# A change to a kernel

A Trainium2 kernel in Tile. Each change is traced through the code before it is run; then its result is given, and at the end why.

## The inputs

From the reference program:

~~~python
D_MODEL = 1024
BATCH = 1
SEQ = 2048
DEPTH = 1
CHUNK = 64
MEM_LEN = 256
FOX_HEADS = 8
FOX_HEAD_DIM = 64
FOX_WIDTH = FOX_HEADS * FOX_HEAD_DIM
POOL_WIDTH = D_MODEL - FOX_WIDTH
POOL_WINDOWS = (2, 4, 8, 16)
POOL_GROUPS = len(POOL_WINDOWS)
POOL_GROUP_DIM = POOL_WIDTH // POOL_GROUPS
IN_COLS = 3 * FOX_WIDTH + POOL_WIDTH + FOX_HEADS
MEM_HEADS = 4
MEM_HEAD_DIM = 128
MEM_WIDTH = MEM_HEADS * MEM_HEAD_DIM
D_FF = ((-(-8 * D_MODEL // 3) + 255) // 256) * 256
Q_BLOCK = 128
EPS = 1e-6
kernel_name = "fox_pool_hybrid_encoder"
_drawn_inputs = setup_inputs
def setup_inputs(seed: int = 0) -> dict:
    key = jax.random.key(seed)
    ks = jax.random.split(key, 24)
    f32 = jnp.float32
    D = D_MODEL
    def nrm(k, shape, fan_in):
        return jax.random.normal(k, shape, f32) * (fan_in ** -0.5)
    def gain(k, shape):
        return 1.0 + 0.05 * jax.random.normal(k, shape, f32)
    return {
        "x": jax.random.normal(ks[0], (BATCH, SEQ, D), f32),
        "mem": jax.random.normal(ks[1], (BATCH, MEM_LEN, D), f32),
        "g_mix": gain(ks[2], (DEPTH, D)),
        "w_in": nrm(ks[3], (DEPTH, D, IN_COLS), D),
        "b_forget": 3.0 + 0.5 * jax.random.normal(ks[4], (DEPTH, FOX_HEADS), f32),
        "g_q_fox": gain(ks[5], (DEPTH, FOX_HEAD_DIM)),
        "g_k_fox": gain(ks[6], (DEPTH, FOX_HEAD_DIM)),
        "w_pool": nrm(ks[7], (DEPTH, POOL_GROUPS, POOL_GROUP_DIM, POOL_GROUP_DIM), POOL_GROUP_DIM),
        "pool_scale": gain(ks[8], (DEPTH, POOL_WIDTH)),
        "w_out": nrm(ks[9], (DEPTH, D, D), D),
        "g_mem_q": gain(ks[10], (DEPTH, D)),
        "g_mem_kv": gain(ks[11], (DEPTH, D)),
        "w_mem_q": nrm(ks[12], (DEPTH, D, MEM_WIDTH), D),
        "w_mem_kv": nrm(ks[13], (DEPTH, D, 2 * MEM_WIDTH), D),
        "g_q_mem": gain(ks[14], (DEPTH, MEM_HEAD_DIM)),
        "g_k_mem": gain(ks[15], (DEPTH, MEM_HEAD_DIM)),
        "w_mem_out": nrm(ks[16], (DEPTH, MEM_WIDTH, D), MEM_WIDTH),
        "g_ffn": gain(ks[17], (DEPTH, D)),
        "w_gate_up": nrm(ks[18], (DEPTH, D, 2 * D_FF), D),
        "w_down": nrm(ks[19], (DEPTH, D_FF, D), D_FF),
    }
def setup_inputs(seed=0):
    import zlib
    import numpy as np
    out = dict(_drawn_inputs(seed))
    spreads = {}
    factors = {'g_q_fox': 6.075,
     'g_k_fox': 5.966,
     'g_mem_q': 8.0,
     'g_mem_kv': 8.0,
     'g_q_mem': 8.0,
     'g_k_mem': 8.0,
     'g_ffn': 8.0}
    for name, (base, spread) in spreads.items():
        noise = np.random.default_rng([zlib.crc32(name.encode()), seed]).standard_normal(out[name].shape)
        drawn = base * np.exp(spread * noise) if base else spread * noise
        out[name] = __import__('jax').numpy.asarray(drawn.astype(out[name].dtype))
    for name, factor in factors.items():
        out[name] = (out[name] * factor).astype(out[name].dtype)
    return out
~~~

## The kernel

This version passes the check below. Parts that the changes do not touch are left out, as marked.

~~~python
from contextlib import ExitStack
import concourse.bass as bass
import concourse.tile as tile
from concourse import mybir
from concourse.masks import make_identity
from concourse._compat import with_exitstack
F32 = mybir.dt.float32
F32R = mybir.dt.float32r
AF = mybir.ActivationFunctionType
ALU = mybir.AluOpType
AX = mybir.AxisListType
PSUM = bass.MemoryType.PSUM
DRAM = bass.MemoryType.DRAM
P = 128
S = 2048
D = 1024
KD = D // P
NT = S // P
H = 8
# ... lines 20 to 23 left out
MEM = 256
MH = 4
MW = MH * P
# ... lines 27 to 29 left out
BIG = 3.0e38
# ... lines 31 to 33 left out
def block_kernel(ctx: ExitStack, tc: tile.TileContext, x, xT, memT, cols, rows, w_qkvf, w_p, w_pool, w_out,
# ... lines 35 to 38 left out
    act, dve, pool, pe, sp = nc.scalar, nc.vector, nc.gpsimd, nc.tensor, nc.sync
    def opened(stack, name, bufs=1, **kw):
        return stack.enter_context(tc.tile_pool(name=name, bufs=bufs, reuse_waits="tile", **kw))
    def f(ap):
        return ap.bitcast(F32)
    def sub_hi(lo, src, hi, eng=None):
        (eng or dve).tensor_tensor(out=lo, in0=src, in1=f(hi), op=ALU.subtract)
    def mm3(ps, st, mv, first, last, goes_on=False):
        (sh, sl), (mh, ml) = st, mv
        pe.matmul(ps, lhsT=sh, rhs=mh, start=first, stop=False, skip_group_check=goes_on)
        pe.matmul(ps, lhsT=sh, rhs=ml, start=False, stop=False, skip_group_check=goes_on)
        pe.matmul(ps, lhsT=sl, rhs=mh, start=False, stop=last, skip_group_check=goes_on)
    def rsqrt(outp, ms, inv_n=None):
        if inv_n is not None:
            pool.tensor_scalar(out=ms, in0=ms, scalar1=inv_n, scalar2=EPS, op0=ALU.mult, op1=ALU.add)
        else:
            pool.tensor_scalar(out=ms, in0=ms, scalar1=EPS, scalar2=None, op0=ALU.add)
        n = ms.shape[-1]
        pool.tensor_tensor(out=outp, in0=ms, in1=mhalf[:, :n], op=ALU.pow)
    cst = opened(ctx, "cst")
    dr = opened(ctx, "dr", space=DRAM)
# ... lines 60 to 90 left out
    h1d = [dr.tile([P, D], F32, name=f"h1d{n}") for n in range(NT)]
    h2d = [dr.tile([P, D], F32, name=f"h2d{n}") for n in range(NT)]
    xTk = xT.rearrange("(k p) t -> p k t", p=P)
    B = 256
# ... lines 95 to 114 left out
        tiles = []
# ... lines 116 to 120 left out
    def x_split(tiles, part=None, qs=range(4)):
        for q in qs:
# ... lines 123 to 130 left out
            m, lo = xsl.take(F32R)
# ... lines 132 to 140 left out
        act.activation(hi, raw, AF.Copy, scale=gain)
        dve.scalar_tensor_tensor(out=lo, in0=raw, scalar=gain, in1=f(hi), op0=ALU.mult, op1=ALU.subtract)
    def split(hi, lo, raw, gain=None, eng=None):
        if gain is None:
            act.copy(hi, raw)
            sub_hi(lo, raw, hi, eng)
        else:
            split_gain(hi, lo, raw, gain)
# ... lines 149 to 153 left out
    with ExitStack() as c0:
# ... lines 155 to 164 left out
        def token_rstd(ssp, outp):
            ms = xp.tile([P, 2], F32, tag="ms", name="ms", bufs=2)
# ... lines 167 to 181 left out
        def split_kv(k):
            t_ = slab(k % 3, dt=F32R)
            hi, lo = t_[:, :2 * MW], t_[:, 2 * MW:]
# ... lines 185 to 203 left out
        for k in range(KD):
# ... lines 205 to 210 left out
            for m in range(2):
                ms_ = slice(m * P, (m + 1) * P)
                for a in range(2):
                    as_ = slice(a * MW, (a + 1) * MW)
# ... lines 215 to 231 left out
        mvh, mvl = (t_.rearrange("p (m c) -> p m c", m=2) for t_ in mkv[2:])
        mks, msk = ([zp.tile([P, MH, P], F32, tag="st", name="mks", bufs=4) for _ in range(2)] for _ in range(2))
# ... lines 234 to 239 left out
        def mem_key_norms():
            for m in range(2):
                act.activation(msk[m][:], mks[m][:], AF.Square)
                ms = zp.tile([P, MH], F32, tag="mkms", name="mkms", bufs=2)
# ... lines 244 to 257 left out
        with ExitStack() as c1:
            zpp = opened(xstack, "zpp", space=PSUM)
            def project(i, j, hs, ls, ns, k_outer=False):
                zps = {n: zpp.tile([P, ZB], F32, tag="z", name="zps", bufs=4) for n in ns}
                ts = slice(j * P, (j + 1) * P)
# ... lines 263 to 277 left out
            def normed_heads(i, z):
# ... lines 279 to 288 left out
                ms = zp.tile([P, 2 * H], F32, tag="zms", name="zms", bufs=2)
# ... lines 290 to 304 left out
            def to_heads(i, zr, qs):
                for q in qs:
                    st = zp.tile([P, 4, P], F32, tag="st", name="st", bufs=4)
# ... lines 308 to 323 left out
                w_raw[k] = zp.tile([P, 4, P], F32, tag="st", name="wpr", bufs=4)[:].rearrange("p a c -> p (a c)")
# ... lines 325 to 393 left out
    with xstack:
        wq_ = opened(xstack, "wo_pool", side="right")
        pt = opened(xstack, "pt", side="right")
        def load_split(pl, src, name, eng=None):
            hi = pl.tile([P, 512], F32R, name=name + "h")
            lo = pl.tile([P, 512], F32R, name=name + "l")
            raw = zp.tile([P, 4, P], F32, tag="st", name="wr", bufs=4)
# ... lines 401 to 458 left out
        def out_pool(b, poh, pol):
            for j in range(2):
                i = 2 * b + j
                ts = slice(j * P, (j + 1) * P)
                xr = pt.tile([P, D], F32, tag="xr", name="xr", bufs=4)
                sp.dma_start(xr[:], x[i * P:(i + 1) * P, :])
                for a in range(2):
                    ps = tpp.tile([P, 512], F32, tag="tp", name="oo", bufs=3)
# ... lines 467 to 469 left out
                    as_ = slice(a * 512, (a + 1) * 512)
# ... lines 471 to 502 left out
        with in_order():
            prev, mxs, pos, cum = None, {}, {}, cumulated()
            for n in range(NB + 2):
# ... lines 506 to 528 left out
                if n == NB:
                    lstack.close()
                    hp = opened(hps, "hp")
# ... lines 532 to 545 left out
    def load_cat(i):
        c = hp.tile([P, NT, P], F32R, tag="v", name="v", bufs=2)
        cats[i] = c[:, :NG], c[:, NG:2 * NG], f(c[:, 2 * NG:3 * NG])
        sp.dma_start(cats[i][2], catT[i // 4][:, i % 4 * P:(i % 4 + 1) * P].rearrange("(k p) t -> p k t", p=P))
    def split_cat(i):
        hi, lo, raw = cats[i]
        dve.tensor_copy(hi, raw)
        sub_hi(lo, raw, hi)
    with ExitStack() as c0:
# ... lines 555 to 560 left out
        def later(n, fn):
            due.append([n, fn])
        def tick():
            for e_ in due:
                e_[0] -= 1
            for e_ in [e_ for e_ in due if e_[0] <= 0]:
                due.remove(e_)
                e_[1]()
        def score_items(unit):
# ... lines 570 to 574 left out
            for q in range(4):
# ... lines 576 to 578 left out
                unit["rows"].append(s)
                cm = hp.tile([P, 512], F32, tag="cm", name="cm", bufs=3)
                w_ = (q + 1) * P
                pool.affine_select(out=cm[:, :w_], in_=cb[:, 512 * b:512 * b + w_], pattern=[[-1, w_]],
                                   compare_op=ALU.is_ge, fill=BIG, base=q * P, channel_multiplier=1)
                mx = tpool.tile([P, 5], F32, tag="mx", name="mx", bufs=8)
                for c in range(b + 1):
                    w = min(512, n - 512 * c)
                    wn = max(256, w)
                    cs = slice(512 * c, 512 * c + w)
                    ps = sps.tile([P, 512], F32, tag="s", name="sps", bufs=3)
                    for a, kk in enumerate((kh, kl)):
                        pe.matmul(ps[:, :wn], lhsT=qs[:, i * P:(i + 1) * P], rhs=kk[:, 512 * c:512 * c + wn],
                                  start=(a == 0), stop=(a == 1))
                    dve.tensor_tensor_reduce(out=s[:, cs], in0=ps[:, :w], in1=(cm[:, :w] if c == b else cb[:, cs]),
                                             scale=1.0, scalar=BIG, op0=ALU.add, op1=ALU.min, accum_out=mx[:, c:c + 1])
                    if c == b:
# ... lines 596 to 599 left out
                        def expo(s=s, l=l, q=q, ng=ng, n=n, g=0):
                            w2 = min(1024, n - 1024 * g)
                            sl = slice(1024 * g, 1024 * g + w2)
                            act.activation(s[:, sl], s[:, sl], AF.Exp, bias=ng, scale=-1.0, accum_out=l[:, q, g:g + 1])
# ... lines 604 to 608 left out
        def inverse(unit):
# ... lines 610 to 612 left out
            pool.tensor_tensor(out=li[:], in0=l[:, :, 0], in1=l[:, :, 1], op=ALU.add)
            dve.reciprocal(li[:], li[:])
            sp.dma_start(ld[4 * h + b], li[:])
            later(BACK, lambda: inverse_back(unit))
        def inverse_back(unit):
            h, b = unit["u"]
            unit["lb"] = lbs = tpool.tile([DH, 512], F32, tag="lbs", name="lbs", bufs=3)
            sp.dma_start(lbs[:], ld[4 * h + b].rearrange("t q -> (t q)").partition_broadcast(DH))
        def finish(unit, acc):
            h, b = unit["u"]
            fo = tpool.tile([DH, 512], F32, tag="fo", name="fo", bufs=3)
            act.copy(fo[:], acc[DH:, :])
            dve.tensor_tensor(out=fo[:], in0=acc[:DH, :], in1=fo[:], op=ALU.add)
            later(SCALE, lambda: scale(unit, fo))
        def scale(unit, fo):
# ... lines 628 to 632 left out
        def value_items(unit):
# ... lines 634 to 639 left out
            def weighted(j, qa, ph, pl):
                for pm in (ph, pl):
                    state["n"] += 1
                    pe.matmul(acc[:, qa * P:], lhsT=v[:, j, :], rhs=pm[:, qa * P:], start=state["n"] == 1,
                              stop=state["n"] == 2 * nk)
            def step(flush=False):
                for e_ in list(wait):
                    e_[0] -= 1
                    if e_[0] < 0 or flush:
                        wait.remove(e_)
                        weighted(*e_[1])
            for j in range(nk):
# ... lines 652 to 658 left out
                if qa < q0:
                    for t_ in (ph, pl):
                        pool.memset(f(t_[:, qa * P:q0 * P]), 0.0)
                sl = slice(q0 * P, 512)
                nchunk[0] += 1
                lag = LAG
                if nchunk[0] % SHARE == 0 and 0 < j < nk - 4 and not (h == H - 1 and b >= 2):
                    lag += 2
                    pf = tpool.tile([P, 512], F32, tag="pf", name="pf", bufs=2)
                    act.copy(pf[:], tp[:])
                    pool.tensor_tensor(out=ph[:], in0=pf[:], in1=ones[:, 0:1].to_broadcast([P, 512]), op=ALU.mult)
                    sub_hi(pl[:], pf[:], ph[:], pool)
                else:
                    act.copy(ph[:, sl], tp[:, sl])
                    sub_hi(pl[:, sl], tp[:, sl], ph[:, sl])
                wait.append([lag, (j, qa, ph, pl)])
# ... lines 675 to 681 left out
        units = [dict(u=(h, b)) for h in range(H) for b in range(NT // 4)]
        def halves(pl):
            t_ = [slab(n, pl, F32R) for n in range(4)]
            return [(t_[n // 4][:, n % 4 * 512:(n % 4 + 1) * 512], t_[2 + n // 4][:, n % 4 * 512:(n % 4 + 1) * 512])
                        for n in range(8)]
        def load_w_of():
            parts = halves(hpa)
            for n, (hi, lo) in enumerate(parts):
                wof[n // 2, n % 2] = hi, lo
                def load(n=n, hi=hi, lo=lo):
                    g, a = n // 2, n % 2
                    raw = spool.tile([P, 512], F32, tag="s0", name="wofr", bufs=4)
                    sp.dma_start(raw[:], w_out[g * P:(g + 1) * P, a * 512:(a + 1) * 512])
                    later(14, lambda: split(hi, lo, raw[:], eng=pool))
                later(14 + 4 * n, load)
        def load_w_q():
            parts = halves(hpb)
            for c in range(4):
                raw = spool.tile([P, 1024], F32, tag="s1", name="wqr", bufs=4)
                sp.dma_start(raw[:].rearrange("p (k c) -> p k c", k=2),
                             w_mem_q[c * 2 * P:(c + 1) * 2 * P, :].rearrange("(k p) c -> p k c", p=P))
                for n in range(2 * c, 2 * c + 2):
                    wq[n] = hi, lo = parts[n]
                    job = lambda hi=hi, lo=lo, n=n, v=raw[:, n % 2 * 512:(n % 2 + 1) * 512]: \
                          split(hi, lo, v, g_mem_q[:, n:n + 1])
                    if n < 4:
                        later(6 + 4 * n, job)
                    else:
                        rest.append(job)
        def all_scores():
            for un in units:
# ... lines 713 to 717 left out
                elif h + 1 == H and b == 2:
# ... lines 719 to 745 left out
    def turn(bank, src, n, hi, lo, gain=None):
        for q in range(0, n, 4):
            tp = bank()
            for e_ in range(4):
                pe.transpose(tp[:, e_], src[:, q + e_], ident[:])
            if gain is None:
                act.copy(hi(q), tp[:])
                sub_hi(lo(q), tp[:], hi(q))
            else:
                act.activation(hi(q), tp[:], AF.Copy, scale=gain)
                dve.scalar_tensor_tensor(out=lo(q), in0=tp[:], scalar=gain, in1=f(hi(q)), op0=ALU.mult,
                                         op1=ALU.subtract)
    FT = 512
    hTd = [dr.tile([KD, P, FT], F32, name=f"hTd{n}") for n in range(S // FT)]
    actd = [[dr.tile([P, FT], F32, name=f"act{t}b{n}") for n in range(S // FT)] for t in range(NF)]
    SLABS = ("x11", "x12", "s2", "s1")
    NK = NF // 2
    wsum = [{f"t{n}": dr.tile([P, FT], F32, name=f"wt{n}k{k}") for n in range(1, 5)} for k in range(NK)]
    act_sum = [[{f"s{n}": dr.tile([P, FT], F32, name=f"as{n}k{k}p{p_}") for n in range(1, 5)} for k in range(NK)]
               for p_ in range(2)]
    late_d = {op: [dr.tile([P, FT], F32, name=f"{op}d{j}") for j in range(4)] for op in ("s3", "s4")}
    ops = {}
    def slab_op(op):
        n = SLABS.index(op)
        hi, lo = (slab(2 * (n % 2) + c, (hpa, hpb)[n // 2], F32R) for c in range(2))
        ops[op] = [(hi[:, j * FT:(j + 1) * FT], lo[:, j * FT:(j + 1) * FT]) for j in range(4)]
    def token_ops(ps_, j, raw, names, eng=dve):
        x11, x12, x21, x22 = raw
        for n, x_ in enumerate(raw):
            sp.dma_start(x_, hTd[2 * ps_ + n // 2][j + 4 * (n % 2)])
        tt = lambda o, p_, q_, op, e_=dve: e_.tensor_tensor(out=o, in0=p_, in1=q_, op=op)
        def put(nm, v):
            if nm in names:
                split(*ops[nm][j], v)
            elif nm in late_d:
                pool.dma_start(late_d[nm][j][:], v)
        put("x11", x11)
        put("x12", x12)
        put("x22", x22)
        tt(x22, x21, x22, ALU.add)
        tt(x21, x11, x21, ALU.subtract, eng)
        yield
        tt(x11, x22, x11, ALU.subtract)
        put("s2", x11)
        put("s1", x22)
        put("s3", x21)
        tt(x12, x12, x11, ALU.subtract, eng)
        put("s4", x12)
        yield
    LATE = 4
    def turn_normed(i, q, hn, tp, st):
        for e_ in range(4):
            pe.transpose(tp[:, e_], hn[:, e_ * P:(e_ + 1) * P], ident[:])
        dve.tensor_tensor(out=st[:], in0=tp[:], in1=gffn[:, q:q + 4].unsqueeze(2).to_broadcast([P, 4, P]), op=ALU.mult)
        pool.dma_start(hTd[i // 4][q:q + 4, :, i % 4 * P:(i % 4 + 1) * P].rearrange("k p t -> p k t"), st[:])
    def raw_in_v(j):
        v = hp.tile([P, 4, FT], F32, tag="v", name="xraw", bufs=2)
        return [v[:, n] for n in range(4)]
    places = []
    def word_pair():
        if not places:
            places.extend(range(8))
        t_ = pair_place(places.pop(0))
        return t_[:, 0], t_[:, 1]
    def weights_raw(t, pl, tag):
        raw = pl.tile([P, KD, 2, P], F32, tag=tag, name="graw", bufs=2 if tag == "v" else 1)
        sp.dma_start(raw[:], w_gu[t].rearrange("p (k a c) -> p k a c", k=KD, a=2))
        return raw
    def weight_ops(raw):
        b = {(kh, a): raw[:, 4 * kh:4 * kh + 4, a] for kh in range(2) for a in range(2)}
        quad = lambda v: v.rearrange("p (k c) -> p k c", k=4)
        sum_ = lambda n: quad(hp.tile([P, FT], F32, tag="cm", name=n, bufs=3)[:])
        w = {}
        def put(nm, v):
            w[nm] = hi, lo = word_pair()
            split(quad(hi), quad(lo), v)
        sub = lambda o, p_, q_: dve.tensor_tensor(out=o, in0=p_, in1=q_, op=ALU.subtract)
        put("b11", b[0, 0])
        put("b21", b[1, 0])
        t1 = sum_("t1")
        sub(t1, b[0, 1], b[0, 0])
        t2 = sum_("t2")
        sub(t2, b[1, 1], t1)
        put("t2", t2)
        put("t1", t1)
        sub(b[0, 1], b[1, 1], b[0, 1])
        put("t3", b[0, 1])
        sub(b[1, 0], b[1, 0], t2)
        put("t4", b[1, 0])
        put("b22", b[1, 1])
        return w
    wwp = opened(hps, "wwp")
    wdp = opened(hps, "wdp")
    last_pair = []
    def pair_place(n):
        return (last_pair[0] if n == 7 else wwp).tile([P, 2, 512], F32R, tag=f"ww{n}", name=f"ww{n}", bufs=1)
    with ExitStack() as c0:
        ptp = opened(c0, "ptp")
        h1p = opened(c0, "h1p")
        w4 = opened(c0, "w4")
# ... lines 846 to 852 stand in the diff
        def load_tile(i):
            h1s[i] = h1t(i)
            for c in (i, i + 1):
                if c < NT and c not in cats:
                    load_cat(c)
                    split_cat(c)
        def out_fox(i, a):
            h1, (hi, lo, _) = h1s[i], cats[i]
            ps = bigp.tile([P, 512], F32, tag="mm", name="mmps", bufs=2)
            for g in range(NG):
# ... lines 863 to 868 stand in the diff
            junk = ptp.tile([P, D], F32, tag="pm", name="junk", bufs=2)
            ms = tk.tile([P, 1], F32, tag="hms", name="hms", bufs=2)
            act.activation(junk[:], h1[:], AF.Square, scale=1.0 / 32.0, accum_out=ms[:])
            r = tk.tile([P, 1], F32, tag="hr", name="hr", bufs=3)
            rsqrt(r[:], ms[:])
            hT = wdp.tile([P, 2, KD, P], F32R, tag="wd", name="hT", bufs=1)
            hTh, hTl = hT[:, 0], hT[:, 1]
            transposed(h1[:].rearrange("p (k d) -> p k d", k=KD), KD, lambda q: hTh[:, q:q + 4],
                       lambda q: hTl[:, q:q + 4])
            return r, hTh, hTl
        def query_norm(r, hTh, hTl):
            ps = bigp.tile([P, 512], F32, tag="mm", name="mmps", bufs=2)
            for k in range(KD):
                mm3(ps[:], (hTh[:, k], hTl[:, k]), wq[k], k == 0, k == KD - 1)
            mq = hp.tile([P, MH, P], F32, tag="cm", name="mq", bufs=3)
            act.activation(mq[:].rearrange("p h d -> p (h d)"), ps[:], AF.Copy, scale=r[:])
            sq = hp.tile([P, MH, P], F32, tag="cm", name="mqsq", bufs=3)
            act.activation(sq[:], mq[:], AF.Square)
            ms4 = tk.tile([P, MH], F32, tag="ms4", name="ms4", bufs=2)
            dve.tensor_reduce(out=ms4[:], in_=sq[:], axis=AX.X, op=ALU.add)
            r4 = tk.tile([P, MH], F32, tag="r4", name="r4", bufs=2)
            rsqrt(r4[:], ms4[:], 1.0 / P)
            pool.tensor_tensor(out=mq[:], in0=mq[:], in1=r4[:].unsqueeze(2).to_broadcast([P, MH, P]), op=ALU.mult)
            return mq
        def query_t(mq):
            mqt = pair_place(4)[:].rearrange("p a (h t) -> p a h t", h=MH)
            mqh, mql = mqt[:, 0], mqt[:, 1]
            transposed(mq[:], MH, lambda q: mqh, lambda q: mql, gqm[:])
            return mqh, mql
        def softmax(mqh, mql):
            sc = bigp.tile([P, MH, MEM], F32, tag="sc", name="scps", bufs=1)
            for h in range(MH):
                mm3(sc[:, h], (mqh[:, h], mql[:, h]), (mkh[:, h], mkl[:, h]), True, True)
            ng = tk.tile([P, MH], F32, tag="ng4", name="ng4", bufs=2)
            dve.tensor_reduce(out=ng[:], in_=sc[:], axis=AX.X, op=ALU.max, negate=True)
            pm = ptp.tile([P, MH, MEM], F32, tag="pm", name="pm", bufs=2)
            l4 = tk.tile([P, MH], F32, tag="l4", name="l4", bufs=2)
            for h in range(MH):
                act.activation(pm[:, h], sc[:, h], AF.Exp, bias=ng[:, h:h + 1], scale=1.0, accum_out=l4[:, h:h + 1])
            dve.reciprocal(l4[:], l4[:])
            pool.tensor_tensor(out=pm[:], in0=pm[:], in1=l4[:].unsqueeze(2).to_broadcast([P, MH, MEM]), op=ALU.mult)
            return pm
        def weights_tm(pm, pTh, pTl, j):
            ts = slice(j * P, (j + 1) * P)
# ... lines 913 to 949 stand in the diff
            for q in range(0, KD, 4):
                turn_normed(i, q, hn[:, q * P:(q + 4) * P], bigp.tile([P, 4, P], F32, tag="tp", name="tp2", bufs=2),
                            hp.tile([P, 4, P], F32, tag="cm", name="hst", bufs=3))
        def token_steps():
            for j in range(4):
                yield from token_ops(0, j, raw_in_v(j), SLABS)
        todo = token_steps()
        tokens = lambda n: [next(todo, None) for _ in range(n)]
        with in_order(EN.SP):
            qd, mqd, qtd, pmd, pts, mod = {}, {}, {}, {}, {}, {}
            for n in range(2):
                load_tile(n)
                for a in range(2):
                    out_fox(n, a)
            qd[0] = query(h1s[0])
# ... lines 965 to 976 stand in the diff
                    load_tile(i)
                    if not ahead:
                        for a in range(2):
                            out_fox(i, a)
                if n < 2:
# ... lines 982 to 996 stand in the diff
                if n == NT:
                    head_raw = weights_raw(0, wdp, "wd")
                if n >= NT - 1:
                    tokens(1)
                i = n - 1
                if 0 <= i < NT:
                    pmd[i] = softmax(*qtd.pop(i))
                i = n - 2
                if 0 <= i < NT:
                    if i % 2 == 0:
                        pts[i // 2] = [ptp.tile([P, MH, 2, B], F32R, tag=t, name=t, bufs=1) for t in ("pTh", "pTl")]
# ... lines 1008 to 1041 stand in the diff
        last_pair.append(fb)
        temp = lambda n: fb.tile([P, FT], F32, tag="t", name=n, bufs=14)[:]
        bank = lambda n: fps.tile([P, FT], F32, tag=f"bk{n}", name=f"bk{n}", bufs=1)[:]
        OPS = ("x11", "x12", "s2", "s1", "s3", "s4", "x22")
        def late_ops():
            for op in ("s4", "s3", "x22"):
                ops[op] = [tuple(fb.tile([P, FT], F32R, tag=f"{op}{c}{j}", name=f"{op}{c}{j}", bufs=1)[:]
                                 for c in "hl") for j in range(4)]
        def load_late(op):
            late_raw[op] = [temp("xr") for _ in range(4)]
            for j in range(4):
                sp.dma_start(late_raw[op][j], hTd[1][j + 4] if op == "x22" else late_d[op][j][:])
        def put_late(op):
            for j in range(4):
                split(*ops[op][j], late_raw[op][j])
        late_raw = {}
        def late_tile(i):
            halves = [temp("h2") for _ in range(2)]
            ms = fb.tile([P, 2], F32, tag="fms", name="fms", bufs=2)
            for a, hv in enumerate(halves):
                sp.dma_start(hv, h2d[i][:, a * FT:(a + 1) * FT])
                act.activation(bank(6 + a), hv, AF.Square, scale=1.0 / 32.0, accum_out=ms[:, a:a + 1])
            pool.tensor_tensor(out=ms[:, 0:1], in0=ms[:, 0:1], in1=ms[:, 1:2], op=ALU.add)
            r = fb.tile([P, 1], F32, tag="fr", name="fr", bufs=2)
            rsqrt(r[:], ms[:, 0:1])
            for hv in halves:
                act.activation(hv, hv, AF.Copy, scale=r[:])
            def turn_(a):
                turn_normed(i, 4 * a, halves[a], bank(6 + a).rearrange("p (k t) -> p k t", k=4),
                            fb.tile([P, 4, P], F32, tag="hst", name="hst", bufs=1))
            return turn_
        def down_sums(k):
            raw = down_raw.pop(k)
            b11, b12, b21, b22 = (raw[:, n] for n in range(4))
            sub = lambda o, p_, q_: pool.tensor_tensor(out=o, in0=p_, in1=q_, op=ALU.subtract)
            t3 = temp("t3")
            sub(t3, b22, b12)
            sub(b12, b12, b11)
            sub(b22, b22, b12)
            sub(b21, b21, b22)
            for nm, v in (("t3", t3), ("t1", b12), ("t2", b22), ("t4", b21)):
                pool.dma_start(wsum[k][nm][:], v)
        down_raw = {}
        def load_down(k):
            down_raw[k] = raw = wdp.tile([P, 4, FT], F32, tag="wd", name="wdr", bufs=1)
            for c in range(2):
                sp.dma_start(raw[:, 2 * c:2 * c + 2],
                             w_down[:, (2 * k + c) * P:(2 * k + c + 1) * P, :].rearrange("a p c -> p a c"))
        def act_sums(ps_, k, blocks, names):
            to = lambda nm: act_sum[ps_][k][nm]
            for nm in names:
                p_, q_, op = dict(s3=("a11", "a21", ALU.subtract), s1=("a21", "a22", ALU.add),
                                  s2=("s1", "a11", ALU.subtract), s4=("a12", "s2", ALU.subtract))[nm]
                blocks[nm] = temp(nm)
                pool.tensor_tensor(out=blocks[nm], in0=blocks[p_], in1=blocks[q_], op=op)
                pool.dma_start(to(nm)[:], blocks[nm])
        def product(ps, wop, xop, first):
            for j in range(4):
                cs = slice(j * P, (j + 1) * P)
                mm3(ps, (wop[0][:, cs], wop[1][:, cs]), ops_now[xop][j], first and j == 0, j == 3, not first)
        def gate_up(ps_, between, follow, head, turned=0):
            prev = None
            blocks = {}
            for t in range(NF + 1):
                cur = None
                if t < NF:
                    for job in between.get((t, 0), ()):
                        job()
                    w = head if t == 0 and head else weight_ops(weights_raw(t, hp, "v"))
                    for job in between.get((t, 1), ()):
                        job()
                    a, b, c = (bank(3 * ((t + turned) % 2) + n) for n in range(3))
                    cur = dict(t=t, w=w, a=a, b=b)
                    product(a, w["b11"], "x11", True)
                    s1 = temp("s1")
                    act.copy(s1, a)
                    for job in between.get((t, 2), ()):
                        job()
                else:
                    next(follow)
                if prev:
                    k, odd = divmod(prev["t"], 2)
                    product(prev["a"], prev["w"]["t4"], "x22", False)
                    g1 = temp("g1")
                    act.activation(g1, prev["a"], AF.Silu)
                    dve.tensor_tensor(out=prev["s3"], in0=prev["s3"], in1=g1, op=ALU.mult)
                    blocks["a22" if odd else "a21"] = prev["s3"]
                    pool.dma_start(actd[prev["t"]][2 * ps_ + 1][:], prev["s3"])
                    if odd:
                        act_sums(ps_, k, blocks, ("s1", "s2"))
                if cur:
                    product(c, w["b21"], "x12", True)
                    dve.tensor_tensor(out=s1, in0=c, in1=s1, op=ALU.add)
                    act.activation(s1, s1, AF.Silu)
                    cur["s1"] = s1
                else:
                    next(follow)
                if prev:
                    product(prev["b"], prev["w"]["b22"], "s4", False)
                    dve.tensor_tensor(out=prev["s2"], in0=prev["b"], in1=prev["s2"], op=ALU.add)
                    dve.tensor_tensor(out=prev["s2"], in0=prev["s2"], in1=prev["s1"], op=ALU.mult)
                    blocks["a12" if odd else "a11"] = prev["s2"]
                    pool.dma_start(actd[prev["t"]][2 * ps_][:], prev["s2"])
                    act_sums(ps_, k, blocks, ("s4",) if odd else ("s3",))
                if cur:
                    product(a, w["t2"], "s2", False)
                    cur["s2"] = temp("s2")
                    act.copy(cur["s2"], a)
                    for job in between.get((t, 3), ()):
                        job()
                    product(b, w["t1"], "s1", True)
                    product(a, w["t3"], "s3", False)
                    cur["s3"] = temp("s3")
                    act.copy(cur["s3"], a)
                    dve.tensor_tensor(out=cur["s3"], in0=b, in1=cur["s3"], op=ALU.add)
                prev = cur
        def down(ps_, between):
            X, Y = ((0, 1, 2, 6), (3, 4, 5, 7))[::1 if ps_ == 0 else -1]
            wd = lambda a, odd: lambda k: w_down[a, (2 * k + odd) * P:(2 * k + odd + 1) * P, :]
            ad = lambda half, odd: lambda k: actd[2 * k + odd][2 * ps_ + half][:]
            ws = lambda nm: lambda k: wsum[k][nm][:]
            as_ = lambda nm: lambda k: act_sum[ps_][k][nm][:]
            products = ((ad(0, 0), wd(0, 0), X, True, "11"), (ad(0, 1), wd(0, 1), Y, True, "11"),
                        (as_("s2"), ws("t2"), X, False, "12"), (as_("s1"), ws("t1"), Y, True, "22"),
                        (as_("s3"), ws("t3"), X, False, "22"), (as_("s4"), wd(1, 1), Y, False, "12"),
                        (ad(1, 1), ws("t4"), X, False, "21"))
            outs = {}
            step, raw = 0, None
            for n, (xs, wsrc, banks, begins, to) in enumerate(products):
                ps = [bank(m) for m in banks] if begins else held[banks]
                if begins:
                    held = {**(held if n else {}), banks: ps}
                last = n == len(products) - 1
                place = lambda j: (slice((4 * (2 * ps_ + int(to[0]) - 1) + j) * P, (4 * (2 * ps_ + int(to[0]) - 1) + j + 1) * P),
                                   slice((int(to[1]) - 1) * FT, int(to[1]) * FT))
                def part(j, k, x, w):
                    mm3(ps[j], (x[0][:, j * P:(j + 1) * P], x[1][:, j * P:(j + 1) * P]), w,
                        begins and k == 0, k == NK - 1, not begins)
                def residual(j):
                    o = temp("o")
                    rows_, cs = place(j)
                    sp.dma_start(o, h2d[rows_.start // P][:, cs])
                    return o
                def take(j, fresh):
                    o = outs[to][j]
                    dve.tensor_tensor(out=o, in0=ps[j], in1=o, op=ALU.add)
                    if not fresh or to == "21":
                        rows_, cs = place(j)
# ... lines 1190 to 1192 left out
                for k in range(NK):
                    for job in between.get(step, ()):
                        job()
                    if step % 2 == 0:
                        raw = hp.tile([P, 4, FT], F32, tag="v", name="draw", bufs=2)
                    m = 2 * (step % 2)
                    x, w = word_pair(), word_pair()
                    sp.dma_start(raw[:, m], xs(k))
                    sp.dma_start(raw[:, m + 1], wsrc(k))
                    split(*x, raw[:, m])
                    split(*w, raw[:, m + 1])
# ... lines 1204 to 1219 left out
        with in_order(EN.SP):
            for op in ("s3", "x22", "s4"):
# ... lines 1222 to 1224 left out
            early = {(0, 2): [lambda: put_late("s3")], (0, 3): [lambda: put_late("x22")], (1, 1): [lambda: put_late("s4")]}
            for n in range(LATE):
                early[4 + 2 * n, 1] = [lambda n=n: turns.update({n: late_tile(NT - LATE + n)})]
                for a in range(2):
                    early.setdefault((5 + 2 * n + a, 1 - a), []).append(lambda n=n, a=a: turns[n](a))
            for k in range(NK):
                early.setdefault((2 * k, 1), []).append(lambda k=k: load_down(k))
                early.setdefault((2 * k + 1, 1), []).append(lambda k=k: down_sums(k))
            def next_ops(j):
# ... lines 1234 to 1238 left out
                for _ in token_ops(1, j, [raw[:, n] for n in range(4)], OPS):
                    pass
            for ps_ in range(2):
# ... lines 1242 to 1244 left out
                for _ in after:
                    pass
def _laid_out(inp):
# ... lines 1248 to 1260 left out
    arr = {
# ... lines 1262 to 1266 left out
        "w_mem_kv": a["w_mem_kv"][0], "w_mem_out": a["w_mem_out"][0],
# ... lines 1268 to 1272 left out
def kernel(**inputs):
# ... lines 1274 to 1277 left out
    for name, a in _laid_out(inputs).items():
        arrays[f"in_{name}_dram"] = a
        args.append(nc.dram_tensor(f"in_{name}_dram", a.shape, mybir.dt.from_np(a.dtype), kind="ExternalInput").ap())
    args.append(nc.dram_tensor("out_0_dram", (S, D), F32, kind="ExternalOutput").ap())
# ... lines 1282 to 1284 left out
    return r.results[0]["out_0_dram"].reshape(1, S, D)
~~~

## The check

Each version is built for the chip and then run in the instruction-level simulator with its race detector on. The run must end, and the outputs must be finite and agree with the reference within bounds. A version can fail by a data race, a semaphore race, a deadlock, NaN or inf, wrong values, a read of memory that it has not written, or a refusal by the build. The simulator fills memory that was never written with NaN and refuses most reads of bytes that still belong to an earlier tile. Tile gives a tile its slot at its first write; tiles of one tag take their slots in the order in which the code first writes them, while other ready work may be reordered; a deadlock over slots is found when the kernel is built.

## Change 1, to the kernel above

~~~diff
--- before.py
+++ after.py
@@ -846,7 +846,7 @@
         tk = opened(c0, "tk")
         bigp = opened(c0, "bigp", space=PSUM)
         def h1t(i):
-            h1 = h1p.tile([P, D], F32, tag="h1", name="h1", bufs=6)
+            h1 = h1p.tile([P, D], F32, tag="h1", name="h1", bufs=3)
             sp.dma_start(h1[:], h1d[i][:])
             return h1
         h1s = {}
@@ -863,6 +863,8 @@
                 mm3(ps[:], (hi[:, g], lo[:, g]), wof[g, a], g == 0, g == NG - 1)
             as_ = slice(a * 512, (a + 1) * 512)
             dve.tensor_tensor(out=h1[:, as_], in0=ps[:], in1=h1[:, as_], op=ALU.add)
+            if a == 1:
+                pool.dma_start(h1d[i][:], h1[:])
         def transposed(src, n, hi, lo, gain=None):
             turn(lambda: bigp.tile([P, 4, P], F32, tag="tp", name="tp2", bufs=2), src, n, hi, lo, gain)
         def query(h1):
@@ -913,37 +915,124 @@
             transposed(pm[:].rearrange("p h (m t) -> p (h m) t", m=2), 2 * MH,
                        lambda q: pTh[:].rearrange("p h m t -> p (h m) t")[:, q:q + 4, ts],
                        lambda q: pTl[:].rearrange("p h m t -> p (h m) t")[:, q:q + 4, ts])
+        HELD, SENT = ("b11", "t2", "t3"), ("b21", "t1", "b22", "t4")
+        wmd = {op: dr.tile([P, 2, 2, 512], F32, name=f"wm{op}d") for op in SENT}
+        wm = {op: w4.tile([P, 2, 2, 512], F32R, name=f"wm{op}") for op in HELD}
+        def mem_out_weights(c):
+            (b11, b12), (b21, b22) = ([t_[:, a] for a in range(2)] for t_ in (
+                wwp.tile([P, 2, 512], F32, tag=f"ww{5 + n}", name=f"wmr{n}", bufs=1) for n in range(2)))
+            for n, raw in enumerate(((b11, b12), (b21, b22))):
+                for a in range(2):
+                    sp.dma_start(raw[a], w_mem_out[(2 * n + c) * P:(2 * n + c + 1) * P, a * 512:(a + 1) * 512])
+            sub = lambda o, p_, q_: dve.tensor_tensor(out=o, in0=p_, in1=q_, op=ALU.subtract)
+            def put(op, v):
+                if op in HELD:
+                    split(wm[op][:, c, 0], wm[op][:, c, 1], v)
+                else:
+                    o = w4.tile([P, 2, 2, 512], F32R, tag="wms", name="wmo", bufs=1)
+                    split(o[:, 0, 0], o[:, 0, 1], v)
+                    pool.dma_start(wmd[op][:, c], f(o[:, 0]))
+            put("b11", b11)
+            put("b21", b21)
+            put("b22", b22)
+            sub(b11, b12, b11)
+            put("t1", b11)
+            sub(b12, b22, b12)
+            put("t3", b12)
+            sub(b22, b22, b11)
+            put("t2", b22)
+            sub(b21, b21, b22)
+            put("t4", b21)
         def mem_values(pTh, pTl):
-            moh, mol = (pair_place(n)[:].rearrange("p a (h t) -> p (a h) t", t=B) for n in (5, 6))
-            for h2 in range(2):
-                mo = bigp.tile([P, 2, B], F32, tag="mo", name="mops", bufs=2)
-                for e_ in range(2):
-                    h = 2 * h2 + e_
-                    hs_ = slice(h * P, (h + 1) * P)
-                    for m in range(2):
-                        mm3(mo[:, e_], (mvh[:, m, hs_], mvl[:, m, hs_]), (pTh[:, h, m], pTl[:, h, m]), m == 0, m == 1)
-                act.copy(moh[:, 2 * h2:2 * h2 + 2], mo[:])
-                sub_hi(mol[:, 2 * h2:2 * h2 + 2], mo[:], moh[:, 2 * h2:2 * h2 + 2])
-            return moh, mol
-        def mem_out(i, h1, mo, a):
-            ts = slice((i % 2) * P, (i % 2 + 1) * P)
-            as_ = slice(a * 512, (a + 1) * 512)
-            ps = bigp.tile([P, 512], F32, tag="mm", name="mmps", bufs=2)
-            for k in range(MH):
-                mm3(ps[:], (mo[0][:, k, ts], mo[1][:, k, ts]), (wm[k, a][0][:], wm[k, a][1][:]),
-                    k == 0, k == MH - 1)
-            dve.tensor_tensor(out=h1[:, as_], in0=ps[:], in1=h1[:, as_], op=ALU.add)
-            if a == 1:
-                pool.dma_start(h2d[i][:], h1[:])
-                if i >= NT - LATE:
-                    return
-                hn = ptp.tile([P, D], F32, tag="pm", name="hn", bufs=2)
-                ms = tk.tile([P, 1], F32, tag="fms", name="fms", bufs=2)
-                act.activation(hn[:], h1[:], AF.Square, scale=1.0 / 32.0, accum_out=ms[:])
-                r = tk.tile([P, 1], F32, tag="fr", name="fr", bufs=2)
-                rsqrt(r[:], ms[:])
-                act.activation(hn[:], h1[:], AF.Copy, scale=r[:])
-                hns[i] = hn
+            mo = bigp.tile([P, MH, B], F32, tag="sc", name="mops", bufs=1)
+            raw = wwp.tile([P, MH, B], F32, tag="ww6", name="mo", bufs=1)
+            for h in range(MH):
+                hs_ = slice(h * P, (h + 1) * P)
+                for m in range(2):
+                    mm3(mo[:, h], (mvh[:, m, hs_], mvl[:, m, hs_]), (pTh[:, h, m], pTl[:, h, m]), m == 0, m == 1)
+                if h % 2:
+                    act.copy(raw[:, h - 1:h + 1], mo[:, h - 1:h + 1])
+            return raw
+        STEPS = ((("x11", "b11", 0, True, (0, 0)), ("x12", "b21", 1, True, (0, 0))),
+                 (("s2", "t2", 0, False, (0, 1)), ("s1", "t1", 1, True, (1, 1))),
+                 (("s3", "t3", 0, False, (1, 1)), ("s4", "b22", 1, False, (0, 1))),
+                 (("x22", "t4", 0, False, (1, 0)),))
+        pairs = {}
+        def sent_place():
+            t_ = w4.tile([P, 2, 2, 512], F32R, tag="wms", name="wms", bufs=1)
+            return [t_[:, c, e_] for c in range(2) for e_ in range(2)]
+        def load_sent(op, place=None):
+            t_ = place or sent_place()
+            for n in range(4):
+                sp.dma_start(f(t_[n]), wmd[op][:, n // 2, n % 2])
+            wm_now[op] = t_
+        wm_now = {}
+        def wm_part(op, c):
+            if op in HELD:
+                return wm[op][:, c, 0], wm[op][:, c, 1]
+            return wm_now[op][2 * c], wm_now[op][2 * c + 1]
+        def mem_ops(r, n):
+            p_ = pairs[r]
+            raw = p_["raw"]
+            x11, x12, x21, x22 = (raw[:, 2 * k:2 * k + 2, t * P:(t + 1) * P] for t in range(2) for k in range(2))
+            t_ = (pair_place(5) if n % 2 == 0 else w4.tile([P, 2, 512], F32R, tag="xop", name="xop", bufs=1))[:]
+            t_ = t_.rearrange("p c (e k t) -> p c e k t", e=2, k=2)
+            tt = lambda o, a, b, op: dve.tensor_tensor(out=o, in0=a, in1=b, op=op)
+            names = [st[0] for st in STEPS[n]]
+            def put(nm, v):
+                e_ = names.index(nm)
+                p_[nm] = t_[:, 0, e_], t_[:, 1, e_]
+                split(*p_[nm], v)
+            if n == 0:
+                put("x11", x11)
+                put("x12", x12)
+            elif n == 1:
+                p_["s"] = sm = tk.tile([P, 2, P], F32, tag="sm", name="sm", bufs=1)[:]
+                tt(sm, x21, x22, ALU.add)
+                put("s1", sm)
+                tt(sm, sm, x11, ALU.subtract)
+                put("s2", sm)
+            elif n == 2:
+                tt(x21, x11, x21, ALU.subtract)
+                put("s3", x21)
+                tt(x12, x12, p_["s"], ALU.subtract)
+                put("s4", x12)
+            else:
+                put("x22", x22)
+        def residuals(r, tag="res", bufs=2):
+            pairs[r] = p_ = {}
+            p_["o"] = []
+            for t in range(2):
+                o = h1p.tile([P, D], F32, tag=tag, name="res", bufs=bufs)
+                sp.dma_start(o[:], h1d[2 * r + t][:])
+                p_["o"].append(o)
+        def mem_out(r, n, sent=True):
+            p_ = pairs[r]
+            for x_, w_, bk, begins, (t, a) in STEPS[n]:
+                if begins:
+                    p_[bk] = bigp.tile([P, 512], F32, tag=f"mb{bk}", name=f"mb{bk}", bufs=1)
+                ps = p_[bk]
+                for c in range(2):
+                    mm3(ps[:], (p_[x_][0][:, c], p_[x_][1][:, c]), wm_part(w_, c), begins and c == 0, c == 1, not begins)
+                o = p_["o"][t][:, a * 512:(a + 1) * 512]
+                dve.tensor_tensor(out=o, in0=ps[:], in1=o, op=ALU.add)
+            if n < 3:
+                mem_ops(r, n + 1)
+            if sent:
+                load_sent(SENT[(n + 1) % 4])
+            if n >= 2:
+                mem_done(2 * r + n - 2, p_["o"][n - 2])
+        def mem_done(i, h1):
+            pool.dma_start(h2d[i][:], h1[:])
+            if i >= NT - LATE:
+                return
+            hn = ptp.tile([P, D], F32, tag="pm", name="hn", bufs=2)
+            ms = tk.tile([P, 1], F32, tag="fms", name="fms", bufs=2)
+            act.activation(hn[:], h1[:], AF.Square, scale=1.0 / 32.0, accum_out=ms[:])
+            r = tk.tile([P, 1], F32, tag="fr", name="fr", bufs=2)
+            rsqrt(r[:], ms[:])
+            act.activation(hn[:], h1[:], AF.Copy, scale=r[:])
+            hns[i] = hn
         hns = {}
         def ffn_turn(i):
             hn = hns.pop(i)
@@ -965,12 +1054,16 @@
             mkv = [pair_place(n)[:].rearrange("p a c -> p (a c)") for n in range(4)]
             mkh, mkl = (t_.rearrange("p (h m) -> p h m", h=MH) for t_ in mkv[:2])
             mvh, mvl = (t_.rearrange("p (m c) -> p m c", m=2) for t_ in mkv[2:])
-            wm = {}
             for n in range(NT + 1):
                 if n < NT:
                     mqd[n] = query_norm(*qd.pop(n))
-                if n - 5 in hns and n < NT:
-                    ffn_turn(n - 5)
+                if n - 6 in hns:
+                    ffn_turn(n - 6)
+                r, odd = divmod(n - 4, 2)
+                if r >= 0 and not odd:
+                    residuals(r)
+                    pairs[r]["raw"] = mem_values(*pts.pop(r))
+                    mem_ops(r, 0)
                 ahead = n < 4
                 i = n + 2 if ahead else n + 1
                 if i < NT and i not in h1s:
@@ -982,15 +1075,9 @@
                     for e_ in range(2 * n, 2 * n + 2):
                         sp.dma_start(f(mkv[e_]), mkvd[e_])
                 elif n < 4:
-                    for h in range(2 * n - 4, 2 * n - 2):
-                        for a in range(2):
-                            wm[h, a] = hi, lo = [w4.tile([P, 512], F32R, name=f"wm{h}{a}{c}") for c in "hl"]
-                            raw = hp.tile([P, 512], F32, tag="cm", name="wmr", bufs=3)
-                            sp.dma_start(raw[:], w_mem_out[h * P:(h + 1) * P, a * 512:(a + 1) * 512])
-                            split(hi[:], lo[:], raw[:])
-                i = n - 3
-                if i % 2 == 1 and 0 <= i < NT:
-                    mod[i // 2] = mem_values(*pts.pop(i // 2))
+                    mem_out_weights(n - 2)
+                    if n == 3:
+                        load_sent("b21")
                 if n == NT - 1:
                     for op in SLABS:
                         slab_op(op)
@@ -1008,34 +1095,39 @@
                     weights_tm(pmd.pop(i), *pts[i // 2], i % 2)
                 if n >= NT - 1:
                     tokens(1)
-                i = n - 4
                 if ahead:
                     out_fox(n + 2, 0)
-                elif i < NT:
-                    mem_out(i, h1s[i], mod[i // 2], 0)
+                else:
+                    mem_out(r, 2 * odd)
                 if n + 1 < NT:
-                    qd[n + 1] = query(h1s[n + 1])
+                    qd[n + 1] = query(h1s.pop(n + 1))
                 if ahead:
                     out_fox(n + 2, 1)
-                elif i < NT:
-                    mem_out(i, h1s.pop(i), mod[i // 2], 1)
+                else:
+                    mem_out(r, 2 * odd + 1)
                 if n < NT:
                     qtd[n] = query_t(mqd.pop(n))
                 if n >= NT - 1:
                     tokens(1)
-            out_mem = lambda i, a: mem_out(i, h1s[i], mod[i // 2], a)
-            out_mem(NT - 3, 0)
+            R = NT // 2 - 1
+            mem_out(R - 1, 2)
             tokens(1)
-            weights_tm(pmd.pop(NT - 1), *pts[NT // 2 - 1], 1)
-            out_mem(NT - 3, 1)
+            weights_tm(pmd.pop(NT - 1), *pts[R], 1)
+            mem_out(R - 1, 3)
             ffn_turn(NT - 5)
-            mod[NT // 2 - 1] = mem_values(*pts.pop(NT // 2 - 1))
+            residuals(R, "h1", 3)
+            pt_ = [ptp.tile([P, 2, 512], F32R, tag="pm", name="wms", bufs=2) for _ in range(2)]
+            load_sent("t1", [t_[:, e_] for t_ in pt_ for e_ in range(2)])
+            pairs[R]["raw"] = mem_values(*pts.pop(R))
+            mem_ops(R, 0)
+            for op, t in (("b22", "pTh"), ("t4", "pTl")):
+                t_ = ptp.tile([P, MH, 2, B], F32R, tag=t, name=t, bufs=1)[:].rearrange("p h m t -> p h (m t)")
+                load_sent(op, [t_[:, e_] for e_ in range(4)])
             tokens(1)
             places.extend((0, 1, 2, 3, 4, 5, 6, 7))
             head = weight_ops(head_raw)
-            for i in range(NT - 2, NT):
-                for a in range(2):
-                    out_mem(i, a)
+            for n in range(4):
+                mem_out(R, n, False)
     with hps, ExitStack() as c0:
         fb = opened(c0, "ffb")
         fps = opened(c0, "fps", space=PSUM)
~~~

### Trace

1. Hunks in order.
 - `h1t`: tag `h1` goes from 6 to 3 slots.
 - `out_fox`: at `a == 1`, h1 is stored to `h1d[i]` on the gpsimd queue.
 - The mem-out product becomes a seven-product scheme. It adds DRAM `wmd`, SBUF `wm` (3 tiles), tags `wms`, `xop`, `sm`, `res`, PSUM tags `mb0`, `mb1`, and reuses `ww5`, `ww6` and `sc`. PSUM tag `mo` goes.
 - Loop: `ffn_turn(n - 6)`, then `residuals`, `mem_values` and `mem_ops(r, 0)` on even trips; `mem_out_weights` at n = 2, 3; two `mem_out` steps per trip.
 - Tail: steps 2 and 3 of pair R-1, then pair R = 7, with `weight_ops(head_raw)` between `mem_ops(R, 0)` and the four `mem_out(R, n, False)`.

2. Algebra. The weights are t1 = b12-b11, t3 = b22-b12, t2 = b22-t1, t4 = b21-t2. The operands are s1 = x21+x22, s2 = s1-x11, s3 = x11-x21, s4 = x12-s2. Bank 0 holds x11·b11, then adds s2·t2, then s3·t3, then x22·t4. Bank 1 holds x12·b21, then restarts with s1·t1 and adds s4·b22. C11 takes the first two; C12 takes U2 and then (s1t1 + s4b22); C22 takes s1t1 and then U3; C21 takes U3 + x22·t4. All four match the product, so the values are right.

3. PSUM banks. `mm` 2, `tp` 2, `sc` 2 (4×256×4 = 4 KiB), `mb0` 1, `mb1` 1: 8 in all, as many as before with `mo`'s 2. In `mem_values`, heads 0 and 1 share a bank, but head 0's group ends (`m == 1`) before head 1's start clears that bank's bits, so no partial sum is lost. `mb0` is continued without `first`, in a bank no other group starts in between; the Trainium skill's PSUM page says bits stay set until the next `first_mm` there, so the continuation adds.

4. SBUF. `h1p`: 24 KiB becomes 12 + 8 = 20. `w4`: 16 tiles of 2 KiB = 32 becomes 24 + 8 + 4 = 36. `sm` adds 1. Net growth is 1 KiB; the total cannot be formed from the printed lines.

5. h1 with 3 slots. Tiles 0 and 1 are loaded ahead, tile 2 at n = 0, and tile 3 at n = 1 in tile 0's slot. Tile 0's last users are `query(h1s[0])` and the `h1d[0]` store, both earlier. At n = 4, i = 5 is already in `h1s`, so nothing loads; at n = 5 tile 6 loads after tile 3's users. `residuals(r)` reads `h1d[2r]` at n = 2r+4, stored at n = 2r-2 or so; the DRAM tile carries the dependency. The `res` slots of pair r-1 end in `mem_done` at n = 2r+3, ahead of their reuse.

6. `wms`, one slot. `load_sent("b21")` at n = 3 follows the `wmo` tiles. Each `mem_out(r, n)` uses its sent operand and then loads `SENT[(n + 1) % 4]`. The last, `mem_out(R - 1, 3)`, loads b21 for R; t1, b22 and t4 go to `pm`, `pTh` and `pTl`. Every `wm_now` name is written before it is read.

7. `pm`, two slots. At n = 2r+5 the order is pm(n-1), hn(2r), junk, hn(2r+1). Can junk wait for ever? It needs hn(2r)'s slot, freed by the transposes of `ffn_turn(2r)` at n = 2r+6. Those need only hn and two `tp` banks. `query_norm` before it waits on junk for its scale, but its matmuls, which stand ahead of the transposes on PE, do not wait on junk. That closes. In the tail, the two `pt_` tiles come after `weights_tm(pmd.pop(NT - 1), ...)` and `ffn_turn(NT - 5)`, so both slots come free.

8. `ww5` and `ww6` in the loop. At n = 4+2r, `raw` takes `ww6` and x11, x12 take `ww5`; step 0 reads them. `mem_ops(r, 1)` takes `xop`, `mem_ops(r, 2)` a new `ww5` tile, `mem_ops(r, 3)` a new `xop`. Each `ww5` predecessor is read only by matmuls earlier in the code (step 0 before `mem_ops(r, 2)`; step 2 of pair r before `mem_ops(r + 1, 0)`). No trip of the loop blocks.

9. `ww5` in the tail. The code order is:
 - `mem_ops(R, 0)`: `pair_place(5)`, tile A (x11, x12).
 - `places.extend((0, 1, 2, 3, 4, 5, 6, 7))` and `weight_ops(head_raw)`. The puts are b11, b21, t2, t1, t3, t4, b22, popping places 0 to 6, so t4 gets place 5: tile B on `ww5`. b22 gets `ww6`.
 - `mem_out(R, 0, False)` reads A and runs `mem_ops(R, 1)` into `xop`.
 - `mem_out(R, 1, False)` runs `mem_ops(R, 2)`: n is even, so `pair_place(5)` again: tile C (s3, s4).
 The tag has `bufs=1`, and its tiles are first written in code order: A, B, C.

10. Who releases each? A goes after the matmuls of `mem_out(R, 0)`; these need only weights and residuals already loaded, so A to B alone does no harm. On `ww6`, head b22 waits for `raw`, whose last reader is `mem_ops(R, 3)`, with no later `ww6` tile in this block. C must wait for B's release, and B is the head's t4 word. Its last reader is `product(prev["a"], prev["w"]["t4"], "x22", False)`, in `gate_up` at t = 1.

11. Can that product run before C? It stands after `c0` closes. Its operand `x22` is a tile of `fb`, its output a bank of `fps`, whose eight `bk` tags take all eight banks and so the ground of `bigp`. `fb` holds 14 temps (28 KiB), 24 late operand tiles (48 KiB) and more, and must lie over the closed pools `ptp` (24 KiB), `h1p` (20) and `w4` (36). Still live there until steps 2 and 3 of pair R: `wm["t3"]`, b22 in `pTh`, t4 in `pTl`, the residual tiles, `xop`. In PSUM `mb0` and `mb1` are live too. Step 2 needs s3 and s4, in C. So C waits on B, B on a `gate_up` product, and that product on space held by pair R, which waits on C.

12. Could lookahead slip through by finding `gate_up`'s first slots only over dead tiles? The pools' exact placement is not printed, so that route cannot be excluded from addresses. It would need `x22`, the s3, x22 and s4 staging temps and banks 0 to 2 all clear of the live tiles, with some 76 KiB laid over an area of about 80 KiB that contains them. An escape is improbable.

13. Weighing. Algebra, banks, sent weights and the loop's slots hold. The one fault is the tail's `ww5` order A, B, C, where the head's word B outlives the block that needs C. It should show as a slot deadlock when the kernel is built.

Verdict before the run: it deadlocks (chance of passing: 5 in 100).

### Result

The version deadlocked.

~~~text
DeadlockException: Deadlock detected!
Tile ww6_15606 (needed by I-15607, InstTensorCopy from kernel.py::145) is waiting for a slot of tag 'ww6' (without tag= or offset=, a tile's tag is its name) of pool 'wwp' (bufs=1); all of that tag's slots are held by mo_15532.
Tile ww5_15648 (needed by I-15650, InstTensorCopy from kernel.py::145) is waiting for a slot of tag 'ww5' (without tag= or offset=, a tile's tag is its name) of pool 'wwp' (bufs=1); all of that tag's slots are held by ww5_15603.
If the tiles on a line above must be live at the same time, raise bufs= for their tag or give some of them another tag.
  line 1374, in kernel: with tile.TileContext(nc) as tc:
~~~

## Trying a fix

Steps 9 and 10 found it: `ww5_15603` is the head's t4 word B, `ww5_15648` is C. The `ww6` line, b22 behind `mo_15532`, follows from it. The repair must put C ahead of B, since the head needs all of places 0 to 6 anyway.

~~~diff
--- before.py
+++ after.py
@@ -1126,7 +1126,7 @@
             tokens(1)
             places.extend((0, 1, 2, 3, 4, 5, 6, 7))
-            head = weight_ops(head_raw)
             for n in range(4):
                 mem_out(R, n, False)
+            head = weight_ops(head_raw)
     with hps, ExitStack() as c0:
         fb = opened(c0, "ffb")
~~~

Tag `ww5` is now first written in the order A, C, B. C waits only for step 0 of pair R, and B for step 2. On `ww6`, b22 waits for the readers of `raw` in `mem_ops(R, 2)` and `mem_ops(R, 3)`, none of which now depends on a head word. No tile or byte is added, and `weight_ops` issues no DMA, so the SP order is unchanged. The risk left is a race or wrong value that the failed build hid, since none of the new product has yet been simulated. Chance of passing: 80 in 100.

The patched version passed the check.

The run confirms that placing `weight_ops(head_raw)` after pair R's four `mem_out` calls cures the deadlock, and that no race or wrong value lay behind it; the patched version was not run on a chip. It gives up the written place of the head's splits, between `mem_ops(R, 0)` and pair R's four steps, and keeps the rest of the change. Putting C ahead of B was not the only possible repair: a second slot or another tag for C would also take it out from behind B, for 4 KiB more, and whether that fits cannot be told from the printed lines. Whether the scheduler still overlaps part of that work is not shown. No other printed place needs the same mend.

## Why change 1 failed

The check and the message give one slot, with its tiles first written in code order; each slot is released after its tile's last use. On a single-slot tag, a tile therefore may not be written ahead of one that a phase still needs, if the first tile's last use itself waits for that phase to end.

Before the change, `mem_values` took places 5 and 6 ahead of `weight_ops(head_raw)`, and the old `mem_out` took no `ww` tile, so no `ww` tile in the tail came after a head word.

On a chip. The build stops while the instructions are being ordered, so no program exists and nothing reaches a chip.

The trace in hindsight. The forecast was right, and steps 9 to 11 decided it. The message names no link through `fb` or `fps`, so that part of the cycle stays likely.

Steps 9 and 10 hold. Step 8 is wrong that each `ww5` predecessor is read only by matmuls: the subtraction in `split` also reads the high half of such a tile, and for pair 0 the `ww5` predecessor is the raw weight tile `wmr0` of `mem_out_weights(1)`, which splits and subtractions read, not matmuls. All these readers also stand earlier in the code, so its conclusion holds. Recounted: the temps and late operands of `fb` are 28 + 48 = 76 KiB, without its `ww7`, `hst` and small tiles, against 24 + 20 + 36 = 80 KiB.

Step 10 noted b22 waiting for `raw`, but did not say that it would be stuck too: `raw` stays held because the splits in `mem_ops(R, 2)` read it and cannot write C.

Step 12 rested on pool placement that is not printed. The build found no escape; the exact overlap stays unnamed. The trace named no second fault, and the patched version's pass shows none.

To carry over. When next-phase tiles are moved in among the tail of a phase that shares their single-slot tags, list each tag's tiles in code order. Where a tile of the old phase comes after one whose last reader lies in the next phase, check that this reader can run before the old phase ends. If it waits for the old phase, through data or through the space of its pools, the order deadlocks.
